# A change to a kernel

A Trainium2 kernel in Tile for eight cores. Each change is traced through the code before it is run; then its result is given, and at the end why.

## The inputs

From the reference program:

~~~python
D_MODEL = 1024
BATCH = 1
SEQ = 2048
DEPTH = 1
CHUNK = 64
N_META = 16
D_MIX = 2 * D_MODEL
SB_WIDTH = D_MIX // 2
SB_HEAD_DIM = 64
SB_HEADS = SB_WIDTH // SB_HEAD_DIM
SB_QBLOCK = 128
SSD_WIDTH = D_MIX - SB_WIDTH
SSD_HEAD_DIM = 64
SSD_HEADS = SSD_WIDTH // SSD_HEAD_DIM
SSD_GROUPS = 2
SSD_HEADS_PER_GROUP = SSD_HEADS // SSD_GROUPS
SSD_STATE = 128
SSD_CONV = 4
SSD_XBC = SSD_WIDTH + 2 * SSD_GROUPS * SSD_STATE
IN_WIDTHS = (SB_WIDTH, SB_WIDTH, SB_WIDTH, SB_WIDTH, SSD_WIDTH, SSD_XBC, SSD_HEADS)
D_IN = sum(IN_WIDTHS)
EPS = 1e-5
DT_MIN = 1e-3
DT_MAX = 1e-1
kernel_name = "hybrid_stickbreak_ssd_block"
_drawn_inputs = setup_float32
def setup_float32(seed: int = 0) -> dict:
    key = jax.random.key(0)
    ks = jax.random.split(key, 13)
    nrm = jax.random.normal
    x = nrm(ks[0], (BATCH, SEQ, D_MODEL), jnp.float32)
    meta_tokens = nrm(ks[1], (N_META, D_MODEL), jnp.float32)
    norm_w = 1.0 + 0.02 * nrm(ks[2], (DEPTH, D_MODEL), jnp.float32)
    w_in = nrm(ks[3], (DEPTH, D_MODEL, D_IN), jnp.float32) * D_MODEL ** -0.5
    conv_w = nrm(ks[4], (DEPTH, SSD_CONV, SSD_XBC), jnp.float32) * SSD_CONV ** -0.5
    conv_b = 0.02 * nrm(ks[5], (DEPTH, SSD_XBC), jnp.float32)
    dt0 = jnp.exp(jax.random.uniform(ks[6], (DEPTH, SSD_HEADS), jnp.float32,
                                     minval=math.log(DT_MIN), maxval=math.log(DT_MAX)))
    dt_bias = dt0 + jnp.log(-jnp.expm1(-dt0))
    a_log = jnp.log(jax.random.uniform(ks[7], (DEPTH, SSD_HEADS), jnp.float32, minval=1.0, maxval=16.0))
    d_skip = 1.0 + 0.1 * nrm(ks[8], (DEPTH, SSD_HEADS), jnp.float32)
    sb_norm_w = 1.0 + 0.02 * nrm(ks[9], (DEPTH, SB_WIDTH), jnp.float32)
    ssd_norm_w = 1.0 + 0.02 * nrm(ks[10], (DEPTH, SSD_WIDTH), jnp.float32)
    w_out = nrm(ks[11], (DEPTH, D_MIX, D_MODEL), jnp.float32) * D_MIX ** -0.5
    final_norm_w = 1.0 + 0.02 * nrm(ks[12], (D_MODEL,), jnp.float32)
    return {"x": x, "meta_tokens": meta_tokens, "norm_w": norm_w, "w_in": w_in,
            "conv_w": conv_w, "conv_b": conv_b, "dt_bias": dt_bias, "a_log": a_log,
            "d_skip": d_skip, "sb_norm_w": sb_norm_w, "ssd_norm_w": ssd_norm_w,
            "w_out": w_out, "final_norm_w": final_norm_w}
def setup_float32(seed=0):
    import zlib
    import numpy as np
    out = dict(_drawn_inputs(seed))
    spreads = {}
    factors = {'meta_tokens': 2.964,
     'conv_b': 3.799,
     'sb_norm_w': 5.717,
     'ssd_norm_w': 5.745,
     'final_norm_w': 2.892}
    for name, (base, spread) in spreads.items():
        noise = np.random.default_rng([zlib.crc32(name.encode()), seed]).standard_normal(out[name].shape)
        drawn = base * np.exp(spread * noise) if base else spread * noise
        out[name] = jnp.asarray(drawn.astype(out[name].dtype))
    for name, factor in factors.items():
        out[name] = (out[name] * factor).astype(out[name].dtype)
    return out
def setup_inputs():
    return {k: jnp.asarray(v).astype(jnp.bfloat16) for k, v in setup_float32(0).items()}
~~~

## The kernel

This version passes the check below. Parts that the changes do not touch are left out, as marked.

~~~python
from concourse import bass, mybir
E = mybir.EngineType
F = mybir.ActivationFunctionType
A = mybir.AluOpType
BF = mybir.dt.bfloat16
F32 = mybir.dt.float32
GROUPS = [list(range(8))]
EPS = 1e-5
CLAMP = float(2 ** 31)
def input_shard_spec():
    return {}
def kernel(tc, ins, outs):
    nc = tc.nc
    out = outs[0]
    x, meta = ins["x"], ins["meta_tokens"]
    w_in, w_out = ins["w_in"], ins["w_out"]
    pid = nc.partition_id()
    def mm(o, l, r, start, stop=True):
        return nc.tensor.matmul(o, l, r, start=start, stop=stop, skip_group_check=True)
    anchor = []
    def behind(i_, first):
        if i_ is not first and anchor:
            tc.add_manual_dep(i_.ins, first.ins.name,
                              mybir.DependencyInfo(mybir.DependencyClass.NoSync, mybir.DependencyReason.DATA),
                              reason="bank start")
# ... lines 26 to 32 left out
    ):
# ... lines 34 to 36 left out
        def zbank():
            return pz.tile([128, 512], F32, name="z", tag="z")
        def bank(dt=F32, n=512):
            return pz.tile([128, n], dt, name="f", tag="z")
        wup = px.tile([128, 512], F32, name="wup", tag="X")
# ... lines 42 to 46 left out
        mt = xp.tile([16, 1024], BF, name="mt", offset=W0 + 18432)
        xres = xp.tile([128, 2, 1024], BF, name="xres", offset=U0 + 32768)
        xown = xp.tile([128, 1024], BF, name="xown", offset=W0 + 16384)
        xt = [xp.tile([128, 1024], BF, name=f"xt{i}", offset=W0 + 2048 * i) for i in range(8)]
        nwb = cst.tile([128, 8], BF, name="nwb")
        nc.scalar.dma_start(out=mt[:], in_=meta[:, :])
        nc.scalar.dma_start(out=nwb[:], in_=ins["norm_w"][0, :].rearrange("(k p) -> p k", p=128))
        def wload(t, o, off, w):
            nc.sync.dma_start(out=t[:, :, o:o + w], in_=wv_in[:, :, bass.ds(off, w)])
        wk_t = cst.tile([128, 8, 128], BF, name="wk_t")
        wq_t = cst.tile([128, 8, 128], BF, name="wq_t")
        wv_t = cst.tile([128, 8, 128], BF, name="wv_t")
        wx_t = xp.tile([128, 8, 384], BF, name="wx_t", offset=E0)
        wg_t = xp.tile([128, 8, 258], BF, name="wg_t", offset=E0 + 6144)
        def xload(i):
            nc.sync.dma_start(out=xt[i][:], in_=x[0, 128 * i:128 * i + 128, :])
# ... lines 63 to 78 left out
        cwb = cst.tile([128, 3, 4], BF, name="cwb")
        cbb = cst.tile([128, 3], BF, name="cbb")
# ... lines 81 to 83 left out
        hv = cst.tile([128, 3, 2], BF, name="hv")
        for i, nm in enumerate(["dt_bias", "a_log", "d_skip"]):
            nc.sync.dma_start(out=hv[:, i, :], in_=ins[nm][0, bass.ds(pid * 2, 2)].partition_broadcast(128))
        def const(name, val, sel=None, dt=BF, fill=0.0, n=128):
            t = cst.tile([128, n], dt, name=name)
            nc.gpsimd.memset(t[:], val)
            if sel is not None:
                op, base, cm, step = sel
                nc.gpsimd.affine_select(out=t[:], in_=t[:], compare_op=op, fill=fill, base=base,
                                        pattern=[[step, n]], channel_multiplier=cm)
            return t
        ident = const("ident", 1.0, (A.is_equal, 0, 1, -1))
        uT = xp.tile([128, 2, 8, 1280], BF, name="uT", offset=U0)
        nc.gpsimd.memset(uT[:, 1, :, 1040:1280], 0.0)
        zero = cst.tile([128, 512], BF, name="zero")
        nc.vector.memset(zero[:], 0.0)
        kT = cst.tile([128, 2304], BF, name="kT")
        nc.gpsimd.memset(kT[:, 2064:2304], 0.0)
        qT = cst.tile([128, 2048], BF, name="qT")
        V = cst.tile([128, 9, 2, 128], BF, name="V")
        xr = xp.tile([128, 2067], BF, name="xr", offset=D0)
        nc.gpsimd.memset(xr[:, 0:3], 0.0)
        br = xp.tile([128, 2, 516], BF, name="br", offset=D0 + 4160)
        b0r = cst.tile([128, 19], BF, name="b0r")
        nc.gpsimd.memset(b0r[:, 0:3], 0.0)
        gz = cst.tile([128, 16, 256], BF, name="gz")
        dtr = cst.tile([128, 17, 2], F32, name="dtr")
        nc.gpsimd.memset(dtr[:], 0.0)
        wm = [cst.tile([128, 2, 128], BF, name=f"wm{h}") for h in range(2)]
        for h in range(2):
            nc.gpsimd.memset(wm[h][:], 0.0)
        cw = cst.tile([128, 3, 4], F32, name="cw")
        cb = cst.tile([128, 3], F32, name="cb")
        hvf = cst.tile([128, 3, 2], F32, name="hvf")
        cdg = cst.tile([128, 4, 128], BF, name="cdg")
        sX = cst.tile([128, 2064], BF, name="sX")
        sB0 = cst.tile([128, 16], BF, name="sB0")
        sBo = xp.tile([128, 2, 512], BF, name="sBo", offset=D0 + 6272)
        sBC = cst.tile([128, 4, 2, 512], BF, name="sBC")
        epst = cst.tile([128, 1], F32, name="epst")
        nc.vector.memset(epst[:], EPS)
        def act(*a, **k):
            i_ = nc.scalar.activation(*a, **k)
            for p_ in anchor:
                tc.add_manual_dep(i_.ins, p_.ins.name,
                                  mybir.DependencyInfo(mybir.DependencyClass.NoSync, mybir.DependencyReason.DATA),
                                  reason="act tables")
            return i_
        def pin(i_):
            tc.keep_in_program_order(i_)
            return i_
        def phase(table):
            anchor[:] = [pin(new_phase(table))]
        def new_phase(table):
            return nc.scalar.preload_act_table_set(table)
        LE, SI = "natural_log_exp_and_others", "silu_and_others"
        le0 = new_phase(LE)
        def rstd_of(ssq, n, name, parts=128):
            l = wk.tile([128, n], F32, name=name + "l", tag="rsl%d" % n, bufs=5)
            r = wk.tile([128, n], F32, name=name + "r", tag="rsr%d" % n, bufs=5)
            act(l[:parts], ssq[:parts], F.Ln, scale=1.0 / 1024, bias=epst[:parts, 0:1])
            act(r[:parts], l[:parts], F.Exp, scale=-0.5)
            return r
        def sumsq(dst, src, eng, parts=128):
            if eng == 0:
                j = xp.tile([128, 1024], BF, name="junkA", offset=D0 + 10560)
                act(j[:parts], src, F.Square, accum_out=dst)
            else:
                j = xp.tile([128, 1024], BF, name="junkV", offset=D0 + 8448)
                nc.vector.scalar_tensor_tensor(j[:parts], src, 1.0, src, op0=A.mult, op1=A.mult, accum_out=dst)
        def U(k, t0, n, step=1):
            s_ = 1 if t0 >= 1024 else 0
            o_ = t0 - 1024 * s_
            return uT[:, s_, k, o_:o_ + n:step] if step > 1 else uT[:, s_, k, o_:o_ + n]
        def copy(dst, src, eng):
            if eng == 0:
                act(dst, src, F.Copy)
            else:
                nc.vector.tensor_copy(dst, src)
        def collective(dst, src, **kw):
            with tc.collective(replica_groups=GROUPS, shared_outs=[dst], sems=1) as cc:
                (recv,) = cc.sems
                cc.remote_dma_broadcast_einops(dst, src, remote_sem=recv, **kw)
                cc.wait_inc(recv, 16, acquire=[dst])
        uo = xp.tile([128, 8, 128], BF, name="uo", offset=C0)
        srcs = {"own": (xown[:], 128), "meta": (mt[:], 16)}
        for i in range(8):
            srcs[i] = (xt[i][:], 128)
        def norm_group(names):
            sq = wk.tile([128, 2], F32, name="sqg", bufs=5)
            for n_, nm in enumerate(names):
                src, parts = srcs[nm]
                if parts < 128:
                    nc.gpsimd.memset(sq[:, n_:n_ + 1], 1.0)
                sumsq(sq[:parts, n_:n_ + 1], src, 0, parts)
            return sq
        def diags(names, r):
            out_ = []
            for n_, nm in enumerate(names):
                parts = srcs[nm][1]
                dg = wk.tile([128, 128], BF, name="dg", bufs=4)
                nc.vector.tensor_scalar(dg[:parts, :parts], ident[:parts, :parts], r[:parts, n_:n_ + 1], None, op0=A.mult)
                out_.append(dg)
            return out_
        def transp_group(names, dgs):
            ev = []
            for n_, nm in enumerate(names):
                src, parts = srcs[nm]
                dg = dgs[n_]
                for hf in range(2):
# ... lines 194 to 197 left out
                    pv = p[:].rearrange("p (k t) -> p k t", k=4)[:, :, 0:parts]
                    ks = slice(4 * hf, 4 * hf + 4)
                    nv = nwb[:, ks].unsqueeze(2)
                    if nm == "own":
                        ev.append((uo[:, ks, :], pv, nv.to_broadcast([128, 4, parts])))
                    else:
                        t0 = 0 if nm == "meta" else 16 + 128 * nm
                        ev.append((uT[:, 0, ks, t0:t0 + parts], pv, nv.to_broadcast([128, 4, parts])))
                    if nm == 7:
                        ev.append((uT[:, 1, ks, 0:16], pv[:, :, 112:128], nv.to_broadcast([128, 4, 16])))
            return ev
        def projT(dst, w, t0, n, eng):
            p = bank()
            for k in range(8):
                i_ = mm(p[:, :n], w[:, k, :], U(k, t0, n), k == 0, k == 7)
                if t0 >= 1024 and anchor and k == 0:
                    pin(i_)
            copy(dst, p[:, :n], eng)
        def proj_v(j0, nj, eng):
            p = bank()
            for j in range(nj):
                for e in range(2):
                    o = 256 * j + 128 * e
                    b = 256 * (j0 + j) + e
                    for k in range(8):
                        st = j == 0 and e == 0 and k == 0
                        i_ = mm(p[:, o:o + 128], U(k, b, 255, 2), wv_t[:, k, :], st, k == 7)
                        if st:
                            first = pin(i_) if anchor else i_
                        behind(i_, first)
            copy(V[:, j0:j0 + nj, :, :], p[:, :256 * nj].rearrange("p (j e c) -> p j e c", j=nj, e=2), eng)
        def proj_k(c, eng):
            projT(kT[:, 16 + 512 * c:528 + 512 * c], wk_t, 16 + 512 * c, 512, eng)
        def proj_q(c, eng):
            p = bank()
            for k in range(8):
                mm(p[:], wq_t[:, k, :], U(k, 16 + 512 * c, 512), k == 0, k == 7)
            copy(qT[:, 512 * c:512 * c + 512], p[:], eng)
        def proj_x(c, eng):
            t0 = 16 + 512 * c
            projT(xr[:, 3 + t0:515 + t0], wx_t[:, :, 0:128], t0, 512, eng)
        def conv(dst, src, i, t0, n):
            a = wk.tile([128, 528], F32, name="cv", bufs=1)
            nc.vector.tensor_scalar(a[:, :n], src[:, t0:t0 + n], cw[:, i, 0:1], None, op0=A.mult)
            for j in range(1, 4):
                nc.vector.scalar_tensor_tensor(dst if j == 3 else a[:, :n], src[:, t0 + j:t0 + j + n], cw[:, i, j:j + 1], a[:, :n],
                                               op0=A.mult, op1=A.add)
        def conv_x(c):
            t0, n = 16 + 512 * c, 512
            p = bank()
            for j in range(4):
                mm(p[:, :n], cdg[:, j, :], xr[:, t0 + j:t0 + j + n], j == 0, j == 3)
            act(sX[:, t0:t0 + n], p[:, :n], F.Silu, bias=cb[:, 0:1])
        def silu(t, i):
            act(t, t, F.Silu, bias=cb[:, i:i + 1])
        def proj_g(i):
            p = bank()
            for k in range(8):
                mm(p[:, :258], U(k, 16 + 128 * i, 128), wg_t[:, k, :], k == 0, k == 7)
            act(gz[:, i, :], p[:, :256], F.Silu if i >= 12 else F.Copy)
            nc.vector.tensor_copy(dtr[:, i + 1, :], p[:, 256:258])
        G = [[0, 1], [2, 3], ["own", "meta"], [4, 5], [6, 7]]
        for _ in range(16):
            mm(wup[:], zero[:, :128], zero[:], True)
        rs = [rstd_of(norm_group(g), 2, "rg") for g in G]
        dgs = diags(G[0], rs[0])
# ... lines 264 to 279 left out
        for j in range(4):
            nc.vector.tensor_scalar(cdg[:, j, :], ident[:], cw[:, 0, j:j + 1], None, op0=A.mult)
        trA = const("trA", 1.0, (A.is_ge, 0, 1, -1))
        ntrA = const("ntrA", -1.0, (A.is_ge, 0, 1, -1))
# ... lines 284 to 287 left out
        def bc_proj(i, t0, n):
            p = bank()
            for k in range(8):
                i_ = mm(p[:, :n], wx_t[:, k, 128 + 128 * i:256 + 128 * i], ubc[:, k, t0:t0 + n], k == 0, k == 7)
                if k == 0:
                    pin(i_)
            copy(br[:, i, t0:t0 + n], p[:, :n], 1)
        ubc = xp.tile([128, 8, 515], BF, name="ubc", offset=D0 + 6272)
        half = (pid % 4) // 2
        nc.sync.dma_start(out=ubc[:], in_=uT[:, bass.ds(half, 1), :, bass.ds((pid % 2) * 512 + 13, 515)].rearrange("p a k t -> p (a k) t"))
        def small():
            projT(xr[:, 3:19], wx_t[:, :, 0:128], 0, 16, 1)
            projT(b0r[:, 3:19], wx_t[:, :, 128:256], 0, 16, 1)
            p = bank()
            for k in range(8):
                mm(p[:16, :2], U(k, 0, 16), wg_t[:, k, 256:258], k == 0, k == 7)
            nc.vector.tensor_copy(dtr[:16, 0, :], p[:16, :2])
        snw_b = cst.tile([128, 16], BF, name="snw_b")
        snw = cst.tile([128, 16], F32, name="snw")
        nc.sync.dma_start(out=snw_b[:, 0:8], in_=ins["sb_norm_w"][0, :].rearrange("(k p) -> p k", p=128))
        nc.sync.dma_start(out=snw_b[:, 8:16], in_=ins["ssd_norm_w"][0, :].rearrange("(k p) -> p k", p=128))
        wo = xp.tile([128, 16, 1024], BF, name="wo", offset=W0)
        nc.sync.dma_start(out=wo[:], in_=w_out[0, :, :].rearrange("(k p) c -> p k c", p=128))
        ysA = xp.tile([128, 8, 2, 128], BF, name="ysA", offset=E0)
        ysD = xp.tile([128, 8, 2, 64], BF, name="ysD", offset=E0 + 4096)
        ysBC = [xp.tile([128, 8, 64], BF, name=f"ysBC{i}", offset=E0 + 6144 + 1024 * i) for i in range(2)]
        units = [(c, j, h) for c in range(4) for j in range(2 * c + 1, -1, -1) for h in range(2)]
        NU = len(units)
        ust = [dict() for _ in units]
        chunk = [dict(X=[None, None], O=None) for _ in range(4)]
        def st_a(us, e, warm):
            c, j, _ = units[us[0]]
            last = j == 2 * c + 1
            q0 = 512 * c
            if e == 0:
                for u in us:
                    ust[u]["e3"] = wk.tile([128, 3, 528], BF, name="e3", bufs=6)
            zs = [zbank() for _ in us]
            b = 256 * j + e
            if warm:
                for z in zs[:0]:
                    mm(z[:], ident[:], zero[:], True)
            for u, z in zip(us, zs):
                hp = slice(64 * units[u][2], 64 * units[u][2] + 64)
                if last:
                    ust[u]["f"] = mm(z[:, 0:272], kT[hp, b:b + 255:2], qT[hp, q0 + 240:q0 + 512], True)
                else:
                    mm(z[:], kT[hp, b:b + 255:2], qT[hp, q0:q0 + 512], True)
            if last:
                b += 256
                for u, z in zip(us, zs):
                    hp = slice(64 * units[u][2], 64 * units[u][2] + 64)
                    behind(mm(z[:, 272:288], kT[hp, b:b + 255:2], qT[hp, q0 + 496:q0 + 512], False), ust[u]["f"])
            for u, z in zip(us, zs):
                e3 = ust[u]["e3"]
                if last:
                    act(e3[:, 1 - e, 240:528], z[:, 0:288], F.Exp, scale=0.125)
                else:
                    act(e3[:, 1 - e, 0:512], z[:], F.Exp, scale=0.125)
        def st_sel(u):
            c, j, h = units[u]
            e3 = ust[u]["e3"]
            def sel(c0, c1, base):
                nc.gpsimd.affine_select(out=e3[:, 0:2, c0:c1], in_=e3[:, 0:2, c0:c1], compare_op=A.is_gt,
                                        fill=0.0, base=base - 1, pattern=[[1, 2], [1, c1 - c0]],
                                        channel_multiplier=-2)
            if j == 2 * c + 1:
                nc.gpsimd.memset(e3[:, 1:3, 128:240], 0.0)
                sel(240, 496, 0)
                sel(512, 528, 0)
            elif j == 2 * c:
                sel(0, 240, 16)
        def rng(u):
            c, j, h = units[u]
            return (240, 528) if j == 2 * c + 1 else (0, 512)
        def st_b(u):
            e3 = ust[u]["e3"]
            lo, hi = rng(u)
            nc.vector.tensor_scalar(e3[:, 0:2, lo:hi], e3[:, 0:2, lo:hi], CLAMP, None, op0=A.min)
            nc.vector.scalar_tensor_tensor(e3[:, 2, lo:hi], e3[:, 1, lo:hi], 1.0, e3[:, 0, lo:hi],
                                           op0=A.add, op1=A.mult)
            lg = wk.tile([128, 528], BF, name="lg", bufs=5)
            ust[u]["lg"] = lg
            eng = nc.vector if u >= 32 else nc.gpsimd
            eng.tensor_tensor(lg[:, lo:hi], e3[:, 1, lo:hi], e3[:, 2, lo:hi], op=A.add)
        def st_ln(u):
            lo, hi = rng(u)
            lg = ust[u]["lg"]
            act(lg[:, lo:hi], lg[:, lo:hi], F.Ln, bias=1.0)
        def st_tr(u):
            c, j, h = units[u]
            lg = ust[u]["lg"]
            if j == 2 * c + 1:
                X = px.tile([128, 512], F32, name="X", tag="X")
                chunk[c]["X"][h] = X
                first = mm(X[:, 240:512], trA[:], lg[:, 240:512], True)
                behind(mm(X[:, 0:16], trA[:], lg[:, 512:528], False), first)
                mm(X[:, 496:512], ones[:], lg[:, 512:528], False)
            else:
                X = chunk[c]["X"][h]
                mm(X[:], trA[:], lg[:, 0:512], False)
        def st_q(u):
            c, j, h = units[u]
            X = chunk[c]["X"][h]
            Q = wk.tile([128, 528], BF, name="Q", bufs=3)
            ust[u]["Q"] = Q
            if j == 2 * c + 1:
                act(Q[:, 240:512], X[:, 240:512], F.Exp, scale=-1.0)
                act(Q[:, 512:528], X[:, 0:16], F.Exp, scale=-1.0)
            else:
                act(Q[:, 0:512], X[:], F.Exp, scale=-1.0)
        def st_co(u):
            c, j, h = units[u]
            X, lg = chunk[c]["X"][h], ust[u]["lg"]
            if j == 2 * c + 1:
                mm(X[:, 0:16], ntrA[:], lg[:, 512:528], False)
                mm(X[:, 240:512], coA[:], lg[:, 240:512], False)
            elif j > 0:
                mm(X[:], coA[:], lg[:, 0:512], False)
        def st_w(u):
            c, j, h = units[u]
            e3, Q = ust[u]["e3"], ust[u]["Q"]
            lo = rng(u)[0]
            nc.vector.tensor_tensor(e3[:, 1:3, lo:512], e3[:, 1:3, lo:512],
                                    Q[:, lo:512].unsqueeze(1).to_broadcast([128, 2, 512 - lo]), op=A.mult)
            if lo:
                nc.vector.tensor_tensor(wm[h][:, :, 112:128], e3[:, 1:3, 512:528],
                                        Q[:, 512:528].unsqueeze(1).to_broadcast([128, 2, 16]), op=A.mult)
        def st_av(u):
# ... lines 417 to 419 left out
            if last and h == 0:
                O = po.tile([128, 512], F32, name="O", tag="O")
                chunk[c]["O"] = O
            O = chunk[c]["O"]
            o = 256 * h
            for e in range(2):
                if last:
                    st = e == 0 and h == 0
                    i_ = mm(O[:, o + 192:o + 256], wm[h][:, e, :], V[:, j + 1, e, 64 * h:64 * h + 64], st)
                    if st:
                        chunk[c]["first"] = i_
                    behind(i_, chunk[c]["first"])
                for i in range(1 if last else 0, 4):
                    i_ = mm(O[:, o + 64 * i:o + 64 * i + 64], e3[:, 1 + e, 128 * i:128 * i + 128],
                            V[:, j, e, 64 * h:64 * h + 64], False)
                    if j >= 2 * c:
                        behind(i_, chunk[c]["first"])
        def st_y(u):
            c, j, h = units[u]
            O, o = chunk[c]["O"], 256 * h
            if j == 0:
                if h == 0:
                    chunk[c]["yb"] = wk.tile([128, 4, 128], BF, name="yb", bufs=2)
# ... lines 443 to 445 left out
                if c < 2:
                    nc.vector.tensor_copy(yb[:, :, 64 * h:64 * h + 64], Ov)
                else:
                    nc.vector.tensor_tensor(yb[:, :, 64 * h:64 * h + 64], Ov, gv, op=A.mult)
        def st_out(c):
            yb = chunk[c]["yb"]
            p = bank(BF, 1024)
            for i in range(4):
                nc.tensor.transpose(p[:, 128 * i:128 * i + 128], yb[:, i, :], ident[:])
            if c < 2:
                nc.vector.tensor_copy(ysA[:, 4 * c:4 * c + 4, 0, :], p[:, 0:512].rearrange("p (i t) -> p i t", i=4))
            else:
                nc.vector.tensor_copy(ysBC[c - 2][:].rearrange("p s t -> p (s t)"), p[:, 0:512])
        NP = NU // 2
        def tick(P, fill):
            def us(i):
                return [2 * i, 2 * i + 1] if 0 <= i < NP else []
            warm = P >= 6
            def slot(i):
                for f in fill[i]:
                    f()
# ... lines 467 to 475 left out
            if us(P):
                qk1 = lambda: st_a(us(P), 1, False)
            for u in us(P - 1):
                st_ln(u)
# ... lines 480 to 490 left out
            for u in us(P):
                st_sel(u)
            if us(P - 3) and units[2 * (P - 3)][1] == 0 and units[2 * (P - 3)][0] == 2:
                st_out(units[2 * (P - 3)][0])
            slot(2)
        ddg = cst.tile([128, 128], BF, name="ddg")
        dcol = cst.tile([128, 1], F32, name="dcol")
        nc.gpsimd.tensor_copy(dcol[0:64], hvf[0:64, 2, 0:1])
        nc.gpsimd.tensor_copy(dcol[64:128], hvf[64:128, 2, 1:2])
        nc.gpsimd.tensor_scalar(ddg[:], ident[:], dcol[:, 0:1], None, op0=A.mult)
        def sm(name, dt=F32):
            return cst.tile([128, 17, 2], dt, name=name)
# ... lines 503 to 506 left out
        av = cst.tile([128, 2], F32, name="av")
        def ssd_prelim(n0, n1):
            n = n1 - n0
            dv, dn, dt_, ac, eA, dE, cD, nac, dA = (ssd[k][:, n0:n1, :] for k in ("dv", "dn", "dt_", "ac", "eA", "dE", "cD", "nac", "dA"))
            def hb(t):
                return t.unsqueeze(1).to_broadcast([128, n, 2])
            if n0 == 0:
                act(av[:], hvf[:, 1, :], F.Exp)
                nc.vector.tensor_scalar(av[:], av[:], -1.0, None, op0=A.mult)
            nc.vector.tensor_tensor(dv, dtr[:, n0:n1, :], hb(hvf[:, 0, :]), op=A.add)
            nc.vector.scalar_tensor_tensor(dn, dv, -1.0, dv, op0=A.mult, op1=A.min)
            act(dn, dn, F.Exp)
            act(dn, dn, F.Ln, bias=1.0)
            nc.vector.scalar_tensor_tensor(dt_, dv, 0.0, dn, op0=A.max, op1=A.add)
            if n0 == 0:
                nc.gpsimd.affine_select(out=dt_[:, 0, :], in_=dt_[:, 0, :], compare_op=A.is_gt, fill=0.0, base=16,
                                        pattern=[[0, 2]], channel_multiplier=-1)
            nc.vector.tensor_tensor(dA, dt_, hb(av[:]), op=A.mult)
            yield
            p = bank()
            f_ = mm(p[:, 0:2 * n], trS[:], dA.rearrange("p a b -> p (a b)"), True)
            behind(mm(p[:, 64:64 + 2 * n], ones[:], dA.rearrange("p a b -> p (a b)"), False), f_)
            yield
            def fl(t):
                return t.rearrange("p a b -> p (a b)")
# ... lines 532 to 535 left out
            act(eA, ac, F.Exp)
            nc.vector.tensor_scalar(nac, ac, -1.0, None, op0=A.mult)
        hst = [cst.tile([128, 128], F32, name=f"hst{i}") for i in range(2)]
        ssd["hi"] = 0
        def bc64(t, n0, n, parts=128):
            return t[:parts, n0:n0 + n, :].unsqueeze(3).to_broadcast([parts, n, 2, 64])
        def r4(ap, n):
            return ap.rearrange("p (n h d) -> p n h d", n=n, h=2)
        def ssd_meta():
            dt_, dE = ssd["dt_"], ssd["dE"]
            p = bank(BF, 1024)
            nc.tensor.transpose(p[:16, 0:128], sX[:, 0:16], ident[:])
            nc.tensor.transpose(p[:16, 256:384], sB0[:], ident[:])
            xd0 = wk.tile([16, 128], BF, name="xd0")
            b0 = wk.tile([16, 128], BF, name="b0")
            nc.vector.tensor_tensor(r4(xd0[:], 1), r4(p[:16, 0:128], 1), bc64(dt_, 0, 1, 16), op=A.mult)
            nc.vector.tensor_tensor(r4(xd0[:], 1), r4(xd0[:], 1), bc64(dE, 0, 1, 16), op=A.mult)
            nc.vector.tensor_copy(b0[:], p[:16, 256:384])
            p = bank()
            mm(p[:, 0:128], b0[:], xd0[:], True)
            nc.vector.tensor_copy(hst[0][:], p[:, 0:128])
            hcur = wk.tile([128, 128], BF, name="hb", bufs=4)
            ssd["h"] = hcur
            nc.vector.tensor_copy(hcur[:], hst[0][:])
        def Bt(n, i=0):
            c, o = (n - 1) // 4, 128 * ((n - 1) % 4)
            return sBC[:, c, i, o:o + 128]
        def ssd_pair(n):
            dt_, dA, eA, dE, cD = (ssd[k] for k in ("dt_", "dA", "eA", "dE", "cD"))
            t0 = 16 + 128 * (n - 1)
            p = bank(BF, 1024)
            for a in range(2):
                ta = t0 + 128 * a
                nc.tensor.transpose(p[:, 128 * a:128 * a + 128], sX[:, ta:ta + 128], ident[:])
                i_ = nc.tensor.transpose(p[:, 256 + 128 * a:384 + 128 * a], Bt(n + a), ident[:])
                if n == 1 and a == 0:
                    pin(i_)
            yield
            xd = wk.tile([128, 256], BF, name="xd", bufs=3)
            xe = wk.tile([128, 256], BF, name="xe")
            bn = wk.tile([128, 256], BF, name="bn")
            nc.vector.tensor_tensor(r4(xd[:], 2), r4(p[:, 0:256], 2), bc64(dt_, n, 2), op=A.mult)
            act(bn[:], p[:, 256:512], F.Copy)
            sg = bank()
            mm(sg[:], ident[:], negm[:].unsqueeze(1).to_broadcast([128, 4, 128]), True)
            for a in range(2):
                for h in range(2):
                    o = 256 * a + 128 * h
                    mm(sg[:, o:o + 128], dA[:, n + a, h:h + 1].to_broadcast([128, 128]), trS[:], False)
            yield
            nc.gpsimd.tensor_tensor(r4(xe[:], 2), r4(xd[:], 2), bc64(dE, n, 2), op=A.mult)
            L = wk.tile([128, 512], BF, name="L")
            for a in range(2):
                for h in range(2):
                    o = 256 * a + 128 * h
                    act(L[:, o:o + 128], sg[:, o:o + 128], F.Exp, bias=ssd["nac"][:, n + a, h:h + 1])
            yield
            cbp = bank()
            f_ = mm(cbp[:, 0:128], Bt(n), Bt(n, 1), True)
            behind(mm(cbp[:, 128:256], Bt(n + 1), Bt(n + 1, 1), False), f_)
            for a in range(2):
                behind(mm(cbp[:, 256 + 128 * a:384 + 128 * a], bn[:, 128 * a:128 * a + 128], xe[:, 128 * a:128 * a + 128], False), f_)
            yield
            def hstep(a):
                src, dst = hst[ssd["hi"]], hst[1 - ssd["hi"]]
                ssd["hi"] = 1 - ssd["hi"]
                for h in range(2):
                    nc.vector.scalar_tensor_tensor(dst[:, 64 * h:64 * h + 64], src[:, 64 * h:64 * h + 64],
                                                   cD[:, n + a, h:h + 1],
                                                   cbp[:, 256 + 128 * a + 64 * h:320 + 128 * a + 64 * h], op0=A.mult, op1=A.add)
                hcur = wk.tile([128, 128], BF, name="hb", bufs=4)
                nc.vector.tensor_copy(hcur[:], dst[:])
                return hcur
            h0 = ssd["h"]
            M = wk.tile([128, 512], BF, name="M")
            nc.vector.tensor_tensor(M[:].rearrange("p (a h t) -> p a h t", a=2, h=2),
                                    L[:].rearrange("p (a h t) -> p a h t", a=2, h=2),
                                    cbp[:, 0:256].rearrange("p (a t) -> p a t", a=2).unsqueeze(2).to_broadcast([128, 2, 2, 128]),
                                    op=A.mult)
            h1 = hstep(0)
            ssd["h"] = hstep(1)
            yield
            y = bank()
            f_ = mm(y[:, 0:128], sX[:, t0:t0 + 128], ddg[:], True)
            behind(mm(y[:, 128:256], sX[:, t0 + 128:t0 + 256], ddg[:], False), f_)
            behind(mm(y[:, 256:384], Bt(n, 1), h0[:], False), f_)
            behind(mm(y[:, 384:512], Bt(n + 1, 1), h1[:], False), f_)
            for a in range(2):
                for h in range(2):
                    o = 128 * a + 64 * h
                    mm(y[:, o:o + 64], M[:, 256 * a + 128 * h:256 * a + 128 * h + 128], xd[:, o:o + 64], False)
            yield
            y1 = wk.tile([128, 256], F32, name="y1", bufs=1)
            nc.vector.tensor_tensor(r4(y1[:], 2), r4(y[:, 256:512], 2), bc64(eA, n, 2), op=A.mult)
            y2 = wk.tile([128, 256], BF, name="y2", bufs=5)
            nc.vector.tensor_tensor(y2[:], y1[:], y[:, 0:256], op=A.add)
            yield
            while not state["gz"]:
                yield
            i = n - 1
            yg = wk.tile([128, 2, 128], BF, name="yg")
            nc.gpsimd.tensor_tensor(yg[:], y2[:].rearrange("p (a d) -> p a d", a=2), gz[:, i:i + 2, 128:256], op=A.mult)
            yield
            p = bank(BF, 1024)
            for a in range(2):
                nc.tensor.transpose(p[:, 128 * a:128 * a + 128], yg[:, a, :], ident[:])
            yield
            if i < 8:
                act(ysA[:, i:i + 2, 1, :], p[:, 0:256].rearrange("p (i t) -> p i t", i=2), F.Copy)
            else:
                s0, m = 2 * (i % 4), (i - 8) // 4
                act(ysD[:, s0:s0 + 4, m, :], p[:, 0:256].rearrange("p (i t) -> p i t", i=4), F.Copy)
        yrA = xp.tile([128, 8, 2, 128], BF, name="yrA", offset=C0)
        yrD = xp.tile([128, 8, 2, 64], BF, name="yrD", offset=C0 + 4096)
        yrBC = xp.tile([128, 8, 2, 64], BF, name="yrBC", offset=C0 + 6144)
        finA = xp.tile([128, 1024], BF, name="finA", offset=C0 + 8192)
        finBC = [xp.tile([128, 512], BF, name=f"finBC{i}", offset=C0 + 10240 + 1024 * i) for i in range(2)]
        gatA = xp.tile([128, 8, 1024], BF, name="gatA", offset=U0)
        gatBC = [xp.tile([128, 8, 512], BF, name=f"gatBC{i}", offset=U0 + 16384 + 8192 * i) for i in range(2)]
        hrA = xp.tile([128, 1024], F32, name="hrA", offset=D0)
        hrBC = [xp.tile([128, 512], F32, name=f"hrBC{i}", offset=D0 + 4096 + 2048 * i) for i in range(2)]
        pairs = cst.tile([128, 128], F32, name="pairs")
        nc.gpsimd.memset(pairs[:], 0.0)
        for b_ in (-64, 0, 64):
            nc.gpsimd.affine_select(out=pairs[:], in_=pairs[:], compare_op=A.not_equal, fill=1.0, base=b_,
                                    pattern=[[-1, 128]], channel_multiplier=1)
        sqA = xp.tile([128, 8, 2, 128], BF, name="sqA", offset=D0 + 8192)
        sqBC = xp.tile([128, 8, 2, 64], BF, name="sqBC", offset=D0 + 8192)
        sqD = xp.tile([128, 8, 2, 64], BF, name="sqD", offset=D0 + 12288)
        def proj_out(lhs, M, k0, n, fine=True):
            p = bank()
            for R in range(8):
                mm(p[:M, :], lhs(R), wo[:, k0 + R, 512 * n:512 * n + 512], R == 0, R == 7)
                if R == 3 and fine:
                    yield
            return p
        def rms_of(sqs, M):
            q = bank()
            for m, f in enumerate(sqs):
                for R in range(8):
                    i_ = mm(q[:M, m:m + 1], f(R), ones[:, 0:1], m == 0 and R == 0, R == 7)
                    if m == 0 and R == 0:
                        first = pin(i_)
                    behind(i_, first)
            n = len(sqs)
            r = wk.tile([128, 2], F32, name="rfin")
# ... lines 682 to 684 left out
        HF = [slice(0, 64), slice(64, 128)]
        def proj_pair(lhs, k0, fine=True, mid=None):
            p = bank()
            for R in range(8):
                for h in range(2):
                    mm(p[HF[h], :], lhs(R), wo[:, k0 + R, 512 * h:512 * h + 512], R == 0, R == 7)
                if R == 3 and mid is not None:
                    mid()
                if R == 3 and fine:
                    yield
            return p
        def rms_pair(sqs):
            q = bank()
            first = [None, None]
            for m, f in enumerate(sqs):
                for R in range(8):
                    for h in range(2):
                        i_ = mm(q[HF[h], m:m + 1], f(R), ones[:, 0:1], m == 0 and R == 0, R == 7)
                        if m == 0 and R == 0:
                            first[h] = pin(i_)
                        behind(i_, first[h])
            n = len(sqs)
            r = wk.tile([128, 2], F32, name="rfin")
            act(r[:, 0:n], q[:, 0:n], F.Ln, scale=1.0 / 1024, bias=epst[:, 0:1])
            act(r[:, 0:n], r[:, 0:n], F.Exp, scale=-0.5)
            return r
        def gather_a():
            od = out[0, 0:1024, :].rearrange("(r p) d -> p r d", p=128)
            collective(gatA[:], finA[:], repeat="R p f -> S p R f")
            for h in range(2):
                nc.sync.dma_start(out=od[:, 4 * h:4 * h + 4, :], in_=gatA[:, 4 * h:4 * h + 4, :])
        def finish_a():
            hr, fin = hrA, finA
            s2 = wk.tile([128, 2], F32, name="s2")
            for n in range(2):
                o = slice(512 * n, 512 * n + 512)
                act(fin[:, o], hr[:, o], F.Square, accum_out=s2[:, n:n + 1])
            r = wk.tile([128, 1], F32, name="rh")
            nc.vector.tensor_tensor(hr[:, 0:512], hr[:, 0:512], fw[:, 0:512], op=A.mult)
            nc.vector.tensor_tensor(r[:], s2[:, 0:1], s2[:, 1:2], op=A.add)
            nc.vector.tensor_tensor(hr[:, 512:1024], hr[:, 512:1024], fw[:, 512:1024], op=A.mult)
            act(r[:], r[:], F.Ln, scale=1.0 / 1024, bias=epst[:, 0:1])
            act(r[:], r[:], F.Exp, scale=-0.5)
            act(fin[:, 0:448], hr[:, 0:448], F.Copy, scale=r[:, 0:1])
            nc.vector.tensor_scalar(fin[:, 448:1024], hr[:, 448:1024], r[:, 0:1], None, op0=A.mult)
        def out_rows(i):
            return out[0, 1024 + 512 * i:1536 + 512 * i, :].rearrange("(r p) d -> p r d", p=64)
        def gather_b():
            collective(gatBC[0][:], finBC[0][:], repeat="R p f -> S p R f")
        def out_b():
            for h in range(2):
                pin(nc.scalar.dma_start(out=out_rows(0)[:, :, 512 * h:512 * h + 512], in_=gatBC[0][HF[h], :, :]))
        def gather_c():
            gat, fin = gatBC[1], finBC[1]
            with tc.collective(replica_groups=GROUPS, shared_outs=[gat[:]], sems=2) as cc:
                for h in range(2):
                    cc.remote_dma_broadcast_einops(gat[HF[h], :, :], fin[HF[h], :], remote_sem=cc.sems[h], repeat="R p f -> S p R f")
                for h in range(2):
                    cc.wait_inc(cc.sems[h], 16, acquire=[gat[HF[h], :, :]])
            for h in range(2):
                nc.sync.dma_start(out=out_rows(1)[:, :, 512 * h:512 * h + 512], in_=gat[HF[h], :, :])
        def finish_pair(i):
            hr, fin = hrBC[i], finBC[i]
            s2 = wk.tile([128, 1], F32, name="s2p")
            act(fin[:], hr[:], F.Square, accum_out=s2[:])
            nc.vector.tensor_tensor(hr[:], hr[:], fwp[:], op=A.mult)
            p = bank()
            pin(mm(p[:, 0:1], pairs[:], s2[:], True))
            r = wk.tile([128, 1], F32, name="rh")
            act(r[:], p[:, 0:1], F.Ln, scale=1.0 / 1024, bias=epst[:, 0:1])
            act(r[:], r[:], F.Exp, scale=-0.5)
            act(fin[:, 0:160], hr[:, 0:160], F.Copy, scale=r[:, 0:1])
            nc.vector.tensor_scalar(fin[:, 160:512], hr[:, 160:512], r[:, 0:1], None, op0=A.mult)
        def final_a():
            collective(yrA[:], ysA[:], rearrange="R p S m t -> S p R m t")
            for _ in range(4):
                yield
            pin(act(sqA[:, :, 0, :], yrA[:, :, 0, :], F.Square))
            pin(nc.vector.tensor_tensor(sqA[:, :, 1, :], yrA[:, :, 1, :], yrA[:, :, 1, :], op=A.mult))
            for _ in range(2):
                yield
            r = rms_of([lambda R: sqA[:, R, 0, :], lambda R: sqA[:, R, 1, :]], 128)
            yield
            for m in (1, 0):
                for n in range(2):
                    p = yield from proj_out(lambda R: yrA[:, R, m, :], 128, 8 * m, n)
                    o = slice(512 * n, 512 * n + 512)
                    nc.vector.scalar_tensor_tensor(hrA[:, o], p[:], r[:, m:m + 1], xres[:, 0, o] if m else hrA[:, o],
                                                   op0=A.mult, op1=A.add)
                    yield
            finish_a()
            yield
            while "b2" not in state:
                yield
            gather_a()
        def final_d():
            collective(yrD[:], ysD[:], rearrange="R p S m t -> S p R m t")
            for _ in range(4):
                yield
            pin(act(sqD[:], yrD[:], F.Square))
            for _ in range(2):
                yield
            r = rms_pair([lambda R: sqD[:, R, 0, :], lambda R: sqD[:, R, 1, :]])
            for i in range(2):
                p = yield from proj_pair(lambda R: yrD[:, R, i, :], 8)
                nc.vector.scalar_tensor_tensor(hrBC[i][:], p[:], r[:, i:i + 1], xres[:, 1, 512 * i:512 * i + 512], op0=A.mult, op1=A.add)
                yield
            state["dd"] = 1
        def final_bc(i):
            collective(yrBC[:, :, i, :], ysBC[i][:], rearrange="R p S t -> S p R t")
            state["b2"] = 1
            yield
            while "dd" not in state:
                yield
            if i == 0:
                pin(nc.vector.tensor_tensor(sqBC[:, :, i, :], yrBC[:, :, i, :], yrBC[:, :, i, :], op=A.mult))
                yield
            else:
                pin(act(sqBC[:, 0:3, i, :], yrBC[:, 0:3, i, :], F.Square))
                pin(nc.vector.tensor_tensor(sqBC[:, 3:8, i, :], yrBC[:, 3:8, i, :], yrBC[:, 3:8, i, :], op=A.mult))
                out_b()
            rr = []
            p = yield from proj_pair(lambda R: yrBC[:, R, i, :], 0, i == 0,
                                     lambda: rr.append(rms_pair([lambda R: sqBC[:, R, i, :]])))
            r = rr[0]
            nc.vector.scalar_tensor_tensor(hrBC[i][:], p[:], r[:, 0:1], hrBC[i][:], op0=A.mult, op1=A.add)
            yield
            finish_pair(i)
            yield
            if i == 1:
                gather_c()
            else:
                gather_b()
        def wo_scale(k):
            pin(nc.vector.tensor_scalar(wo[:, k, :], wo[:, k, :], snw[:, k:k + 1], None, op0=A.mult))
        live, todo = [], [0, 1, 3, 5, 7, 0, 9, 11, 13, 15]
        state = dict(out=[], k=0, pre=None, done=0, gz=False)
        def ssd_step():
            for g in list(live):
                if next(g, 1) == 1:
                    live.remove(g)
                    state["done"] += 1
            if todo and todo[0] == 0:
                if state["pre"] is None:
                    if len(todo) < 6 and not state["gz"]:
                        return
                    state["pre"] = ssd_prelim(0, 9) if len(todo) > 6 else ssd_prelim(9, 17)
                if next(state["pre"], 1) == 1:
                    state["pre"] = None
                    todo.pop(0)
                    state["k"] = 0
                    if len(todo) > 6:
                        ssd_meta()
                return
            if todo and state["k"] % 2 == 0:
                g = ssd_pair(todo.pop(0))
                next(g)
                live.append(g)
            state["k"] += 1
        fin = []
        def fin_step():
            for g in list(fin):
                if next(g, 1) == 1:
                    fin.remove(g)
        def sched():
            ssd_step()
            if state["done"] >= 4 and state["P"] >= 9 and "a" not in state:
                state["a"] = 1
                fin.append(final_a())
            elif state["done"] >= 8 and "d" not in state:
                state["d"] = 1
                fin.insert(0, final_d())
            elif "d" in state and state["P"] >= 15 and "b" not in state:
                state["b"] = 1
                fin.insert(1, final_bc(0))
            fin_step()
        def L(f, *a):
            return lambda: f(*a)
        def cx(c):
            conv(sX[:, 16 + 512 * c:528 + 512 * c] if c else sX[:, 0:528], xr, 0, 16 + 512 * c if c else 0, 512 if c else 528)
        def g(*ii):
            return [L(proj_g, i) for i in ii]
        region.close()
        anchor.append(le0)
        def warm():
            wt = bank()
            for _ in range(2):
                mm(wt[:], ident[:], zero[:], True)
        proj_k(1, 0)
        plan = {
# ... lines 875 to 886 left out
        brec = xp.tile([128, 8, 2, 512], BF, name="brec", offset=C0)
        for P in range(0, NP + 3):
            state["P"] = P
            fl = plan.get(P, [[], [], []])
            if P >= 5:
                for i in range(2 if P == 5 else 0, 3):
                    fl[i].append(sched)
            if P >= 20:
# ... lines 895 to 897 left out
            if P == 3:
# ... lines 899 to 909 left out
                phase(LE)
                pin(nc.vector.tensor_copy(snw[:], snw_b[:]))
                for k in range(16):
                    wo_scale(k)
            if P == 8:
# ... lines 915 to 922 left out
                for c in range(2):
                    nc.gpsimd.tensor_tensor(chunk[c]["yb"][:], chunk[c]["yb"][:], gz[:, 4 * c:4 * c + 4, 0:128], op=A.mult)
                nc.sync.dma_start(out=xres[:, 0, :], in_=x[0, bass.ds(pid * 128, 128), :])
                for i in range(2):
# ... lines 927 to 929 left out
                fw = xp.tile([128, 1024], BF, name="fw", offset=U0 + 36864)
                nc.sync.dma_start(out=fw[:], in_=ins["final_norm_w"][:].partition_broadcast(128))
                fwp = xp.tile([128, 512], BF, name="fwp", offset=U0 + 38912)
                for h in range(2):
                    nc.sync.dma_start(out=fwp[64 * h:64 * h + 64, :], in_=ins["final_norm_w"][512 * h:512 * h + 512].partition_broadcast(64))
                state["gz"] = True
                st_out(0)
                st_out(1)
        print("END", state, len(fin), len(live))
        while live or todo:
            sched()
        while fin or "b" not in state:
            sched()
        st_out(3)
        fc = final_bc(1)
        next(fc)
        wt = bank()
        for _ in range(6):
            mm(wt[:, 0:512], wo[:, 0, 0:128], chunk[3]["yb"][:].rearrange("p i t -> p (i t)"), True)
        for _ in fc:
            pass
~~~

## The check

Each version is built for the chip and then run in the instruction-level simulator with its race detector on. The run must end, and the outputs must be finite and agree with the reference within bounds. A version can fail by a data race, a semaphore race, a deadlock, NaN or inf, wrong values, a read of memory that it has not written, or a refusal by the build. The simulator fills memory that was never written with NaN and refuses most reads of bytes that still belong to an earlier tile. Tile gives a tile its slot at its first write; tiles of one tag take their slots in the order in which the code first writes them, while other ready work may be reordered; a deadlock over slots is found when the kernel is built.

## Change 1, to the kernel above

~~~diff
--- before.py
+++ after.py
@@ -604,7 +604,7 @@
                                                    cD[:, n + a, h:h + 1],
                                                    cbp[:, 256 + 128 * a + 64 * h:320 + 128 * a + 64 * h], op0=A.mult, op1=A.add)
                 hcur = wk.tile([128, 128], BF, name="hb", bufs=4)
-                nc.vector.tensor_copy(hcur[:], dst[:])
+                nc.gpsimd.tensor_copy(hcur[:], dst[:])
                 return hcur
             h0 = ssd["h"]
             M = wk.tile([128, 512], BF, name="M")
@@ -628,7 +628,7 @@
             y1 = wk.tile([128, 256], F32, name="y1", bufs=1)
             nc.vector.tensor_tensor(r4(y1[:], 2), r4(y[:, 256:512], 2), bc64(eA, n, 2), op=A.mult)
             y2 = wk.tile([128, 256], BF, name="y2", bufs=5)
-            nc.vector.tensor_tensor(y2[:], y1[:], y[:, 0:256], op=A.add)
+            nc.gpsimd.tensor_tensor(y2[:], y1[:], y[:, 0:256], op=A.add)
             yield
             while not state["gz"]:
                 yield
~~~

### Trace

1. Hunk 1, in `hstep`: the copy `hcur[:] <- dst[:]` moves from VectorE to GpSimd. `dst` is `hst[0]` or `hst[1]`, an SBUF tile from `cst`, [128,128] F32; `hcur` is tag "hb", 4 slots, BF in `wk`. Hunk 2, in `ssd_pair`: the add `y2 <- y1 + y[:, 0:256]` moves from VectorE to GpSimd. `y1` is SBUF F32 [128,256], `y2` is SBUF BF, and `y` comes from `y = bank()`.

2. Hunk 1, operands. `hst = [cst.tile([128, 128], F32, name=f"hst{i}") for i in range(2)]` uses `cst`, the same pool as `ident`, which `nc.gpsimd.memset` and `affine_select` write. `hcur` comes from `wk`, the pool of `xe` and `yg`, which GpSimd writes already. Both are therefore SBUF. An F32 to BF conversion on GpSimd has a printed counterpart in kind: `nc.gpsimd.tensor_copy(dcol[0:64], hvf[0:64, 2, 0:1])` is a GpSimd copy, and `xe` and `yg` are BF results on that engine. The operands of hunk 1 raise no objection.

3. Hunk 1, order. Does the next-but-one `hstep` overwrite `dst` before GpSimd has read it? For pair n=1, `hi`=0: `hstep(0)` reads hst[0], writes hst[1], and copies hst[1]. `hstep(1)` reads hst[1], writes hst[0], and copies hst[0]. For pair n=3, `hstep(0)` writes hst[1] again, while the copy of hst[1] from pair 1 may still be queued on GpSimd. The write after read now crosses VectorE and GpSimd. Both accesses go through tile access patterns, so Tile records the dependency and emits the semaphore. The same holds for RAW from `scalar_tensor_tensor` to the copy. At the last pair, n=15, nothing later overwrites. This closes on Tile's tracking.

4. Hunk 1, slots of "hb". `ssd_meta` takes allocation 1; pair 1 takes 2 and 3; pair 3 takes 4 and 5. Allocation 5 reuses the slot of allocation 1, read by pair 1's `mm(y[:, 256:384], Bt(n, 1), h0[:], False)`. That matmul waits on nothing produced by pair 3. Allocation 6, in pair 5, needs allocation 2, which is pair 1's h1. Write order within the tag stays in code order, now on one engine except the first. Could GpSimd's queue close a cycle, with a copy waiting on a slot whose release needs a later GpSimd instruction? The release needs the y matmuls, which need M (VectorE), xd, `sX`, `ddg` (GpSimd, written long before) and a `z` bank. A `z` bank is released by readers, which in the unchanged code include no GpSimd instruction on PSUM. No cycle appears there.

5. Hunk 2, operands. Where does `y` live? `def bank(dt=F32, n=512): return pz.tile([128, n], dt, name="f", tag="z")`. The line opening `pz` lies in the omitted lines 26 to 36, so its space argument is unseen. The printed uses settle it: `y` is the output of `mm(y[:, 0:128], sX[:, t0:t0 + 128], ddg[:], True)`, and `mm` is `nc.tensor.matmul`. TensorE has no SBUF write port and can write only PSUM, so every tile passed to it as output is in PSUM. Hence `y[:, 0:256]` is a PSUM operand.

6. Which engine reads it after the change? `nc.gpsimd.tensor_tensor(y2[:], y1[:], y[:, 0:256], op=A.add)` names GpSimd explicitly; it is not `nc.any`, so Tile does not pick another engine. The Trainium skill, on the PSUM page, states that GpSimd has no PSUM read or write port and that any GpSimd operation with a PSUM operand fails the back end's verifier ("GPSIMD Instructions cannot access PSUM").

7. Do the other GpSimd lines contradict this? `xe` takes `xd` and `dE`, where `xd` is a `wk` tile. `yg` takes `y2` and `gz`. `lg` takes `e3`. `ddg` takes `ident` and `dcol`. Each input is SBUF; the PSUM reads around them, such as `xd` from `p[:, 0:256]` and `y1` from `y[:, 256:512]`, are on VectorE, and `bn` from `p` is on ScalarE. The passing code keeps GpSimd off PSUM throughout, and hunk 2 is the sole exception.

8. Is the line reached at all? `todo` holds 1, 3, 5, 7, 9, 11, 13, 15, and `while live or todo: sched()` drives each `ssd_pair` to its end, so the instruction is issued eight times. The wait on `state["gz"]` comes after it. There is no branch that skips it.

9. Weighing. Hunk 1 is legal and ordered. Hunk 2 puts a PSUM operand on an engine without a PSUM port, on every schedule, before any simulated value can matter. The slot order of "y2" is secondary, because the instruction itself is illegal. The expected first failure is a refusal at build over the GpSimd add reading `y`.

Verdict before the run: the build refuses it (chance of passing: 2 in 100).

### Result

The version was refused by the build.

~~~text
ValueError: I-1634 (InstTensorTensor): ins[1], tensor 'f_1569', is in PSUM, which the Pool engine (nc.gpsimd) cannot read or write, and the compiler refuses it. Issue this instruction on nc.vector or nc.scalar, or give it a tensor in SBUF
~~~

## Trying a fix

Steps 5 and 6 found this fault. `ins[1]` of the refused InstTensorTensor is `y[:, 0:256]`, the matmul output from `bank()`, whose tiles carry the name "f", as in `f_1569`. The engine of the `y2` add must return to VectorE; hunk 1 names only SBUF tiles and stays.

~~~diff
--- before.py
+++ after.py
@@ -629,5 +629,5 @@
             nc.vector.tensor_tensor(r4(y1[:], 2), r4(y[:, 256:512], 2), bc64(eA, n, 2), op=A.mult)
             y2 = wk.tile([128, 256], BF, name="y2", bufs=5)
-            nc.gpsimd.tensor_tensor(y2[:], y1[:], y[:, 0:256], op=A.add)
+            nc.vector.tensor_tensor(y2[:], y1[:], y[:, 0:256], op=A.add)
             yield
             while not state["gz"]:
~~~

The add reads PSUM from VectorE again, as in the passing kernel, so the refusal goes. What stays new is the GpSimd copy of `dst` into `hcur`, 16 times over eight pairs. Its operands are SBUF, its values the same F32 to BF rounding, and Tile orders it against both `scalar_tensor_tensor` writes. The remaining risk is a cycle over the four "hb" slots or in the GpSimd queue, which the refusal could have hidden; it looks small. Chance of passing: 93 in 100.

The patched version passed the check.

The run confirms that the `y2` add alone caused the refusal and that the `hcur` copy on GpSimd passes the check; the patched version was not run on a chip. The patch cures the fault and gives up hunk 2. To keep that add on GpSimd, `y[:, 0:256]` could first be copied to an SBUF tile by ScalarE, as `act(bn[:], p[:, 256:512], F.Copy)` does for a bank; no run tested that.

## Why change 1 failed

The rule is that a GpSimd instruction takes no PSUM operand; the Trainium skill's PSUM page states it, and the build enforces it before any value or ordering matters. Before the change the add stood on `nc.vector`, which may read PSUM, and `y` was its only PSUM input, since `y1` lies in SBUF.

On a chip. The build refuses this version, so no program exists and nothing reaches a chip.

The trace in hindsight. The forecast was right, and steps 5 and 6 decided it. Step 2 is false in one support: "An F32 to BF conversion on GpSimd has a printed counterpart in kind", quoting the `dcol` copy; `dcol` and `hvf` are both F32, so that copy converts nothing. Step 4's list of what the y matmuls need leaves out `h0` and `h1`; after hunk 1 GpSimd writes those tiles, all but the one from `ssd_meta`, so they belong in the search for a cycle. The patched version keeps the `hcur` copy on GpSimd and passes, which settles the open points of steps 2 to 4 for the check: operands, order and "hb" slots. Step 5 could not see the left-out `pz` line and did not need it: it proved the memory from the matmul, and the message confirms it.

To carry over. When a compute instruction moves to GpSimd, trace each operand back to its pool or its writer; a tile that a TensorE matmul or transpose writes is in PSUM and the build refuses it there.
